# A change to a kernel

A Trainium2 kernel in raw Bass. Each change is traced through the code before it is run; then its result is given, and at the end why.

## The inputs

From the reference program:

~~~python
D_MODEL = 1024
BATCH = 1
SEQ = 2048
DEPTH = 1
MIX_WIDTH = D_MODEL
ATTN_WIDTH = MIX_WIDTH // 2
SSM_WIDTH = MIX_WIDTH - ATTN_WIDTH
N_ATTN_HEADS = 4
ATTN_HEAD_DIM = ATTN_WIDTH // (2 * N_ATTN_HEADS)
ATTN_VALUE_DIM = 2 * ATTN_HEAD_DIM
Q_BLOCK = 128
SSM_GROUP = 16
N_SSM_GROUPS = SSM_WIDTH // SSM_GROUP
SSM_STATE = 64
DT_MIN = 1e-3
DT_MAX = 1e-1
N_EXPERT_GROUPS = 4
EXPERTS_PER_GROUP = 8
N_EXPERTS = N_EXPERT_GROUPS * EXPERTS_PER_GROUP
TOP_K_INNER = 2
EXPERT_FF = 512
MOE_BLOCK = 128
IN_COLS = 3 * ATTN_WIDTH + SSM_WIDTH
RMS_EPS = 1e-6
kernel_name = "hymba_diffattn_s5_hiermoe_block"
~~~

The reference program's inputs, by name, type and shape:

~~~text
x: float32 [1, 2048, 1024]
norm_attn: float32 [1, 1024]
w_in: float32 [1, 1024, 2048]
lambda_q1: float32 [1, 64]
lambda_k1: float32 [1, 64]
lambda_q2: float32 [1, 64]
lambda_k2: float32 [1, 64]
attn_subln: float32 [1, 128]
ssm_lam_re: float32 [1, 32, 64]
ssm_lam_im: float32 [1, 32, 64]
ssm_log_dt: float32 [1, 32]
ssm_b_re: float32 [1, 32, 64, 16]
ssm_b_im: float32 [1, 32, 64, 16]
ssm_c_re: float32 [1, 32, 16, 64]
ssm_c_im: float32 [1, 32, 16, 64]
ssm_d: float32 [1, 32, 16]
w_glu: float32 [1, 512, 512]
b_glu: float32 [1, 512]
ssm_norm: float32 [1, 512]
w_out: float32 [1, 1024, 1024]
norm_moe: float32 [1, 1024]
w_router_group: float32 [1, 1024, 4]
b_router_group: float32 [1, 4]
w_router_expert: float32 [1, 1024, 32]
b_router_expert: float32 [1, 32]
w_gate: float32 [1, 32, 1024, 512]
w_up: float32 [1, 32, 1024, 512]
w_down: float32 [1, 32, 512, 1024]
norm_final: float32 [1024]
~~~

## The kernel

This version passes the check below. Parts that the changes do not touch are left out, as marked.

~~~python
from contextlib import ExitStack, contextmanager
import math
import numpy as np
import concourse.bass as bass
import concourse.mybir as mybir
F32 = mybir.dt.float32
I32 = mybir.dt.int32
F32R = mybir.dt.float32r
ALU = mybir.AluOpType
ACT = mybir.ActivationFunctionType
AX = mybir.AxisListType
P = 128
SEQ = 2048
D = 1024
KT = D // P
NT = SEQ // P
HEADS = 4
HD = 64
VD = 128
# ... lines 20 to 22 left out
NS = 64
CH = 8
NCH = SEQ // CH
GB = 8
NB = NG // GB
BANK = 512
EPS = 1e-6
SLOPES = [2.0 ** (-8.0 * (h + 1) / HEADS) for h in range(HEADS)]
# ... lines 31 to 38 left out
KSLOTS = 5
# ... lines 40 to 43 left out
def phase_semaphores(nc):
    taken = []
    def sem(name):
        taken.append(nc.alloc_semaphore(name=name))
# ... lines 48 to 57 left out
        return self.nc.alloc_sbuf_tensor_at(name, shape, dt, offset=self.base + int(kib * self.KIB)), kib + size / self.KIB
class Row:
    def __init__(self, placed, kib, end):
        self.placed, self.kib, self.end = placed, kib, end
    def __call__(self, name, shape, dt=F32):
        tile, self.kib = self.placed(name, shape, math.ceil(self.kib * 32) / 32, dt)
        assert self.kib <= self.end, (name, self.kib, self.end)
        return tile
class Shared:
    def __init__(self, nc, sem):
        self.at = at = Placed(nc)
# ... lines 69 to 120 left out
def norm_project_prepare(nc, ident, r8, shared, a, d):
    V, UU, Q, K = 2, 3, 0, 1
    HB = 4
# ... lines 124 to 130 left out
    with ExitStack() as ctx:
        U = shared.U
        sb = Row(shared.at, 160, 206.5)
        at = lambda *args: shared.at(*args)[0]
        sem = ctx.enter_context(phase_semaphores(nc))
        bank = [ctx.enter_context(nc.psum_tensor(f"a_bank{i}", [P, BANK], F32)) for i in range(8)]
# ... lines 137 to 195 left out
        WITH_TILE = 2
# ... lines 197 to 200 left out
        with nc.Block() as block:
            @block.sync
            def _(sp):
# ... lines 204 to 269 left out
                first, later = slice(0, HB), slice(HB, GB)
# ... lines 271 to 293 left out
            def _(pool):
# ... lines 295 to 304 left out
                for half in range(2):
                    part = slice(half * NS, (half + 1) * NS)
# ... lines 307 to 330 left out
            def _(act):
# ... lines 332 to 340 left out
                def w_hi(slot, half, loaded):
                    act.wait_ge(raw_in[half], 16 * loaded)
                    act.activation(whi[:, slot, 4 * half:4 * half + 4], raw[half], ACT.Copy).then_inc(whi_done, 1)
                def rows_hi(i):
                    for h in range(2):
# ... lines 346 to 349 left out
                        act.activation(ht[:, 2 * (i % 4) + h, 0], bank[h][:], ACT.Copy).then_inc(hT_hi, 1)
                def out(n):
# ... lines 352 to 354 left out
                    act.activation(ev[:, n % 4], bank[4 + n % 3][:], ACT.Copy).then_inc(ev_done, 1)
# ... lines 356 to 370 left out
                def batch(b):
# ... lines 372 to 375 left out
                    act.activation(W1[:], v, ACT.Copy).then_inc(wT_used, 1)
                    act.activation(W2[:, :, 0:NS], v[:, :, NS:P], ACT.Copy).then_inc(wT_used, 1)
                    act.activation(W2[:, :, NS:P], v[:, :, 0:NS], ACT.Copy, scale=-1.0).then_inc(wT_used, 1)
                def hi_out(n):
# ... lines 380 to 390 left out
                    act.activation(qk_out[:, hi_slot(n)].bitcast(F32R), bank[4 + n % 3][:], ACT.Copy,
                                   scale=HD ** -0.5 / SLOPES[h] if is_q(n) else 1.0).then_inc(ev_done, 1)
                def parts_store(n):
# ... lines 394 to 396 left out
                    for part, s in enumerate((hi_slot(n), lo_slot(n))):
                        act.dma_start(d["qT" if is_q(n) else "kT"][part, h, :, t * BANK:(t + 1) * BANK], qk_out[:, s]).then_inc(shared.qk_stored[s], 16)
# ... lines 399 to 439 left out
            def _(dve):
                step = Step(dve, prep)
                s = lambda k: sm[:, k, :]
                def norm(i):
                    dve.wait_ge(sq_done, i + 1)
                    dve.tensor_scalar(rstd[:, i:i + 1], ss[:, i:i + 1], 1.0 / D, EPS, ALU.mult, ALU.add).then_inc(rstd_step, 1)
                    dve.wait_ge(sqrt_done, i + 1)
                    dve.reciprocal(rstd[:, i:i + 1], rstd[:, i:i + 1]).then_inc(rstd_step, 1)
# ... lines 448 to 512 left out
                def turn(src, out, cos, sin, t):
                    step(dve.tensor_tensor(out, src, cos, ALU.mult))
                    step(dve.tensor_tensor(t, src, sin, ALU.mult))
                    step(dve.tensor_tensor(out[:, 0], out[:, 0], t[:, 1], ALU.subtract))
                    step(dve.tensor_tensor(out[:, 1], out[:, 1], t[:, 0], ALU.add))
# ... lines 518 to 622 left out
                def prepare_at_unit(n):
                    b, part = WITH_TILE + (n - w_at_unit(WITH_TILE)) // 4, (n - w_at_unit(WITH_TILE)) % 4
# ... lines 625 to 677 left out
            def _(pe):
# ... lines 679 to 711 left out
                def rows(n):
# ... lines 713 to 770 left out
def s5_groups(nc, ident, r8, shared, a, d):
    NP = NG // 2
    with ExitStack() as ctx:
        U, M, Tb = shared.U, shared.taps, shared.tables
        Wb, Qb = shared.mats[:, :, 0], shared.mats[:, :, 1]
        sb, sb_low = Row(shared.at, 128, 144), Row(shared.at, 96, 112)
        sem = ctx.enter_context(phase_semaphores(nc))
        bank = [ctx.enter_context(nc.psum_tensor(f"b_bank{i}", [P, BANK], F32)) for i in range(8)]
# ... lines 779 to 792 left out
        with nc.Block() as block:
            @block.sync
            def _(sp):
# ... lines 796 to 807 left out
            def _(pool):
# ... lines 809 to 820 left out
            def _(dve):
                for p in range(NP):
# ... lines 823 to 839 left out
                    for e in range(2):
# ... lines 841 to 844 left out
                        dve.tensor_tensor_scan(z[:, p % 2, e], r8[:, G:G + 1].to_broadcast([P, NCH]), zi[:, p % 2, e], 0.0,
# ... lines 846 to 848 left out
            def _(act):
# ... lines 850 to 855 left out
                def regroup(p):
                    if p >= 3:
                        act.wait_ge(uT, p - 2)
                    act.activation(Ut[:, p % 3].rearrange("m e t c -> m t e c"),
                                   U[:, :, :, 2 * p * GC:2 * (p + 1) * GC].rearrange("m h j (e c) -> m (h j) e c", e=2),
                                   ACT.Copy).then_inc(regrouped, 1)
                regroup(0)
                regroup(1)
                for p in range(NP):
                    if p + 2 < NP:
                        regroup(p + 2)
                    if p == 6:
                        act.wait_ge(w_glu_in, 16)
                        act.activation(shared.w_glu_hi[:], shared.w_glu[:], ACT.Copy).then_inc(w_hi_done, 1)
# ... lines 870 to 872 left out
                    act.activation(Ug[:, p % 3], bank[p % 2][:].rearrange("p (g m) -> p g m", g=2), ACT.Copy).then_inc(ug_ready, 1)
# ... lines 874 to 878 left out
            def _(pe):
                def u_T(p):
# ... lines 881 to 883 left out
                    for e in range(2):
                        for h in range(2):
                            last = pe.transpose(bank[p % 2][:, e * NCH + h * P:e * NCH + (h + 1) * P],
                                                Ut[:, p % 3, e, CH * h:CH * (h + 1)].rearrange("m j c -> m (j c)"), ident[:])
# ... lines 888 to 902 left out
                def outputs(p):
# ... lines 904 to 912 left out
                    for e in range(2):
                        G = 2 * p + e
                        for h in range(2):
                            o = bank[6 + p % 2][:, e * NCH + h * P:e * NCH + (h + 1) * P]
                            ms = slice(h * P, (h + 1) * P)
# ... lines 918 to 930 left out
def s5_gate(nc, ident, ones, shared, srs, a, d):
    HALF = CH
    with ExitStack() as ctx:
        Y, ramp = shared.U, shared.ramp
        at = lambda *args: shared.at(*args)[0]
        sb = Row(shared.at, 188, 206.5)
        sem = ctx.enter_context(phase_semaphores(nc))
        bank = [ctx.enter_context(nc.psum_tensor(f"g_bank{i}", [P, BANK], F32)) for i in range(8)]
        yT, yT_hi, yT_lo = at("yT", [P, 4, SEQ], 32), at("yT_hi", [P, 4, SEQ], 96, F32R), at("yT_lo", [P, 4, SEQ], 64, F32R)
# ... lines 940 to 945 left out
        ssmT = at("ssmT", [P, 2, 4, BANK], 128)
# ... lines 947 to 951 left out
        act_before = lambda n: sum(by_act(i) for i in range(n))
# ... lines 953 to 955 left out
        part = lambda t, n: t[:].rearrange("p k (h m j) -> p k h m j", h=2, j=CH)[:, :, n // CH, :, n % CH]
        turned = lambda n: bank[n % 4][:].rearrange("p (k m) -> p k m", k=4)
        with nc.Block() as block:
            @block.sync
            def _(sp):
# ... lines 961 to 964 left out
                part_of = lambda name, part: d[name][part, 0].rearrange("(m p) t -> p m t", m=2)[:, :, 0:BANK]
                top, low = slice(0, HD), slice(HD, P)
                for rows, p in ((top, 0), (low, 1)):
                    sp.dma_start(shared.q[rows, 0], part_of("qT", p)).then_inc(shared.first_qk_in, 16)
                for p in range(2):
                    for rows in (top, low):
                        sp.dma_start(shared.k[rows, KSLOTS - 1, p], part_of("kT", p)).then_inc(shared.first_qk_in, 16)
# ... lines 972 to 977 left out
            def _(pool):
# ... lines 979 to 981 left out
                pool.iota(ti, pattern=[[1, SEQ]], base=-(SEQ - P), channel_multiplier=-1).then_inc(ramp_step, 1)
# ... lines 983 to 985 left out
                pool.affine_select(out=t, in_=t, pattern=[[-1, SEQ]], compare_op=ALU.is_ge,
                                   fill=-BIG, base=SEQ - P, channel_multiplier=1).then_inc(ramp_step, 1)
                pool.wait_ge(ramp_step, 3)
            @block.scalar
            def _(act):
                def columns(n):
                    act.wait_ge(yT_psum, n + 1)
                    if by_act(n):
                        act.activation(part(yT, n), turned(n), ACT.Copy).then_inc(yT_act, 1)
                        act.activation(part(yT_hi, n), turned(n), ACT.Copy).then_inc(hi_done, 1)
                    else:
                        act.wait_ge(yT_dve, dve_before(n + 1))
                        act.activation(part(yT_hi, n), part(yT, n), ACT.Copy).then_inc(hi_done, 1)
# ... lines 999 to 1002 left out
                for n in range(16):
# ... lines 1004 to 1006 left out
                    act.activation(sg[:, n % 2], bank[4 + n % 3][:], ACT.Sigmoid, bias=bg[:, n % 4:n % 4 + 1]).then_inc(sig_done, 1)
# ... lines 1008 to 1011 left out
            def _(dve):
                def columns(n):
                    if not by_act(n):
                        dve.wait_ge(yT_psum, n + 1)
                        dve.tensor_copy(part(yT, n), turned(n)).then_inc(yT_dve, 1)
                def columns_lo(n):
# ... lines 1018 to 1022 left out
                    dve.tensor_tensor(part(yT_lo, n), part(yT, n), part(yT_hi, n), ALU.subtract).then_inc(lo_done, 1)
# ... lines 1024 to 1029 left out
                for n in range(16):
                    t, oc = n // 4, n % 4
                    cols = slice(t * BANK, (t + 1) * BANK)
# ... lines 1033 to 1056 left out
                dve.tensor_scalar(srs[:], bank[7][:, 0:NT], 1.0 / SW, EPS, ALU.mult, ALU.add).then_inc(sum_used, 1)
                dve.wait_ge(sum_used, 1)
            @block.tensor
            def _(pe):
                def columns(n):
# ... lines 1062 to 1066 left out
                    for k in range(4):
                        last = pe.transpose(bank[n % 4][:, k * P:(k + 1) * P], Y[:, n // CH, n % CH, k * P:(k + 1) * P], ident[:])
# ... lines 1069 to 1077 left out
                for n in range(16):
                    t, oc = n // 4, n % 4
                    cols, out = slice(t * BANK, (t + 1) * BANK), slice(oc * P, (oc + 1) * P)
                    if n % 8 == 0:
                        pe.wait_ge(hi_done, HALF * (n // 8 + 1))
                        pe.wait_ge(lo_done, HALF * (n // 8 + 1))
                    if n >= 3:
                        pe.wait_ge(sig_done, n - 2)
                    for k in range(4):
                        pe.matmul(bank[4 + n % 3][:], wg_hi[:, k, out], yT_hi[:, k, cols], start=k == 0, stop=False)
                        pe.matmul(bank[4 + n % 3][:], wg_lo[:, k, out], yT_hi[:, k, cols], start=False, stop=False)
                        last = pe.matmul(bank[4 + n % 3][:], wg_hi[:, k, out], yT_lo[:, k, cols], start=False, stop=k == 3)
                    last.then_inc(glu_done, 1)
                    if n < 4:
                        columns(HALF + 2 * n)
                        columns(HALF + 2 * n + 1)
                    if n % 4 == 1 and t:
                        sums(t - 1)
# ... lines 1096 to 1123 stand in the diff
        v_in = [sem(f"v_in{i}") for i in range(2)]
        wo_in = sem("w_out_in")
        qk_done, scored, maxed, exped, inv_done, scale_step, mixed = (
            sem(n) for n in ("qk_done", "scored", "maxed", "exped", "inv_done", "scale_step", "mixed"))
        mapT, aT_ready, pv_chunk, o_used, o_sq = (sem(n) for n in ("mapT", "aT_ready", "pv_chunk", "o_used", "o_sq"))
        fin_dve, fin_act, fin_T, fin_out = (sem(n) for n in ("fin_dve", "fin_act", "fin_T", "fin_out"))
        with nc.Block() as block:
            @block.sync
            def _(sp):
# ... lines 1133 to 1172 stand in the diff
                        x0 = c * BANK + SEQ - P - P * i
# ... lines 1174 to 1180 stand in the diff
                    dve.tensor_reduce(nm[:, s], mx[:, s, :, 0:nch], AX.X, ALU.max, negate=True).then_inc(maxed, 1)
                def mix(u):
                    s, L = u % SLOTS, width(u)
                    dve.wait_ge(exped, 2 * (u + 1))
                    if u >= SLOTS:
                        dve.wait_ge(o_sq, u - SLOTS + 1)
                    dve.reciprocal(ri[:, s], rs[:, s]).then_inc(inv_done, 1)
# ... lines 1188 to 1208 stand in the diff
            @block.scalar
            def _(act):
                def exp(u, m):
# ... lines 1212 to 1218 stand in the diff
                    w = min(BANK, width(u) - c * BANK)
                    act.wait_ge(mapT, n + 1)
                    if n >= 2:
# ... lines 1222 to 1233 stand in the diff
                def root(h):
                    act.wait_ge(fin_dve, 3 * h + 1)
                    act.activation(oss[:, h % 2], oss[:, h % 2], ACT.Sqrt).then_inc(fin_act, 1)
                def finish(h):
                    for t in range(4):
# ... lines 1239 to 1266 stand in the diff
                        else:
                            pe.wait_ge(qk_in[i // GRP], 96 * (h if i == 0 else h + 1))
                    n = pairs_before[u] + c
                    w = min(BANK, width(u) - c * BANK)
# ... lines 1271 to 1279 stand in the diff
                    n = pairs_before[u] + c
                    if n >= 2:
                        pe.wait_ge(aT_ready, n - 1)
# ... lines 1283 to 1303 stand in the diff
                    for t in range(4):
# ... lines 1305 to 1329 stand in the diff
    under = lambda name: nc.alloc_sbuf_tensor_at(name, [P, KT, BANK], F32R, offset=nc.sbuf_base - KT * BANK * 4)
    with ExitStack() as ctx:
        hTl = under("h2T_lo")
        sb = lambda name, shape, dt=F32: ctx.enter_context(nc.sbuf_tensor(name, shape, dt))
        sem = ctx.enter_context(phase_semaphores(nc))
        bank = [ctx.enter_context(nc.psum_tensor(f"d_bank{i}", [P, BANK], F32)) for i in range(8)]
        woh, wol = sb("w_out_hi", [P, KT, D], F32R), sb("w_out_lo", [P, KT, D], F32R)
        wo_second = sb("w_out_second", [P, KT, BANK])
        hTh = under("h2T_hi")
        wo = (wo_first, wo_second)
        wo_in = sem("w_out_second_in")
        ssm = sb("ssmT_tile", [P, 2, 4, P])
        mh, ml = sb("mix_hi", [P, 2, KT, P], F32R), sb("mix_lo", [P, 2, KT, P], F32R)
        wr, wr2 = sb("w_router", [P, KT, W]), sb("w_router_parts", [P, KT, 2 * W], F32R)
        two, logits_T = sb("two_of_each", [2 * W, W]), sb("logits_T", [2 * W, BANK])
        br = sb("b_router", [P, W])
        gain = sb("gain_moe", [P, D])
# ... lines 1347 to 1355 left out
        quarter = [(slice(4 * q, 4 * q + 4), slice(c * BANK, (c + 1) * BANK)) for c in range(2) for q in range(2)]
# ... lines 1357 to 1362 left out
        GR = 4
        of = lambda t: slice(t % GR * P, (t % GR + 1) * P)
# ... lines 1365 to 1367 left out
        with nc.Block() as block:
            @block.sync
            def _(sp):
# ... lines 1371 to 1379 left out
                sp.dma_start(gain[:], a["norm_moe"].to_broadcast([P, D])).then_inc(gain_in, 16)
                sp.dma_start(wr[:, :, 0:NEG], a["w_router_group"][0].rearrange("(p k) n -> p k n", k=KT)).then_inc(wr_in, 16)
                sp.dma_start(wr[:, :, NEG:W], a["w_router_expert"][0].rearrange("(p k) n -> p k n", k=KT)).then_inc(wr_in, 16)
                sp.dma_start(br[:, 0:NEG], a["b_router_group"].to_broadcast([P, NEG])).then_inc(wr_in, 16)
                sp.dma_start(br[:, NEG:W], a["b_router_expert"].to_broadcast([P, NE])).then_inc(wr_in, 16)
# ... lines 1385 to 1401 left out
            def _(pool):
                const.fill(pool, ones)
            @block.scalar
            def _(act):
                def mix_hi(i):
                    if i >= 2:
                        act.wait_ge(mm_done, 2 * (i - 1))
                    act.activation(mh[:, i % 2, 0:4], oT[:, :, i * P:(i + 1) * P], ACT.Copy).then_inc(mh_done, 1)
                    act.wait_ge(ssm_in[i % 2], 16 * (i // 2 + 1))
                    act.activation(mh[:, i % 2, 4:KT], ssm[:, i % 2], ACT.Copy).then_inc(mh_done, 1)
                act.activation(srs[:], srs[:], ACT.Sqrt).then_inc(ssm_root, 1)
                mix_hi(0)
                for n, (ks, cols) in enumerate(quarter):
# ... lines 1415 to 1417 left out
                    act.activation(woh[:, ks, cols], wo[n // 2][:, ks], ACT.Copy).then_inc(woh_done, 1)
                act.wait_ge(wr_in, 64)
                act.activation(wr2[:, :, 0:W], wr[:], ACT.Copy).then_inc(wr2_hi, 1)
                act.wait_ge(wol_done, 4)
                def h2_hi(t):
                    for h in range(2):
# ... lines 1424 to 1426 left out
                        act.activation(hTh[:, 4 * h:4 * h + 4, of(t)], bank[4 + h][:].rearrange("p (k t) -> p k t", k=4), ACT.Copy
                                       ).then_inc(hTh_done, 1)
                def logits_out(g):
# ... lines 1430 to 1432 left out
                    cols = slice(0, size(g) * P)
                    act.activation(logits_T[:, cols], bank[6][0:2 * W, cols], ACT.Copy).then_inc(lgT_out, 1)
                for i in range(NT):
# ... lines 1436 to 1438 left out
                    act.activation(junk[:], x1[:, i % 2], ACT.Square, accum_out=ss[:, i:i + 1]).then_inc(sq_done, 1)
                    act.wait_ge(rstd_step, 2 * i + 1)
                    act.activation(ss[:, i:i + 1], ss[:, i:i + 1], ACT.Sqrt).then_inc(root, 1)
# ... lines 1442 to 1449 left out
            def _(dve):
                def h2_lo(t):
                    for h in range(2):
                        dve.wait_ge(hTh_done, 2 * t + h + 1)
                        dve.tensor_tensor(hTl[:, 4 * h:4 * h + 4, of(t)], bank[4 + h][:].rearrange("p (k t) -> p k t", k=4),
                                          hTh[:, 4 * h:4 * h + 4, of(t)], ALU.subtract).then_inc(hTl_done, 1)
# ... lines 1456 to 1460 left out
                def mix_lo(i):
                    dve.wait_ge(mh_done, 2 * i + 1)
                    dve.tensor_tensor(ml[:, i % 2, 0:4], oT[:, :, i * P:(i + 1) * P], mh[:, i % 2, 0:4], ALU.subtract).then_inc(ml_done, 1)
# ... lines 1464 to 1466 left out
                for n, (ks, cols) in enumerate(quarter):
# ... lines 1468 to 1472 left out
                dve.reciprocal(srs[:], srs[:]).then_inc(ssm_rms, 1)
                dve.wait_ge(ssm_rms, 1)
                dve.tensor_tensor(two[:], ident[0:2 * W, 0:W], ident[0:2 * W, W:2 * W], ALU.add).then_inc(two_set, 1)
                dve.wait_ge(wr2_hi, 1)
                dve.tensor_tensor(wr2[:, :, W:2 * W], wr[:], wr2[:, :, 0:W], ALU.subtract).then_inc(wr2_lo, 1)
                for i in range(NT):
# ... lines 1479 to 1481 left out
                    for h in range(2):
                        cols = slice(h * BANK, (h + 1) * BANK)
# ... lines 1484 to 1493 left out
                    dve.tensor_scalar(ss[:, i:i + 1], ss[:, i:i + 1], 1.0 / D, EPS, ALU.mult, ALU.add).then_inc(rstd_step, 1)
                    dve.wait_ge(root, i + 1)
                    dve.reciprocal(ss[:, i:i + 1], ss[:, i:i + 1]).then_inc(rstd_step, 1)
# ... lines 1497 to 1516 left out
            def _(pe):
                def h2_T(t):
                    pe.wait_ge(h2_done, t + 1)
                    for h in range(2):
                        if t:
                            pe.wait_ge(hTl_done, 2 * t + h - 1)
                        for k in range(4):
                            last = pe.transpose(bank[4 + h][:, k * P:(k + 1) * P], h2[:, t % 2, 4 * h + k:D:KT], ident[:])
# ... lines 1525 to 1548 left out
                def last_router():
                    pe.wait_ge(hTh_done, 2 * NT)
                    for k in range(KT):
                        pe.matmul(bank[0][:, 0:2 * W], hTh[:, k, of(NT - 1)], wr2[:, k], start=k == 0, stop=False)
                    pe.wait_ge(hTl_done, 2 * NT)
                    for k in range(KT):
                        last = pe.matmul(bank[0][:, 0:2 * W], hTl[:, k, of(NT - 1)], wr2[:, k], start=False, stop=k == KT - 1)
                    last.then_inc(lg_done, 1)
                for i in range(NT):
                    pe.wait_ge(mh_done, 2 * i + 2)
                    pe.wait_ge(ml_done, 2 * i + 2)
                    for h in range(2):
                        cols = slice(h * BANK, (h + 1) * BANK)
# ... lines 1562 to 1582 left out
class RouteConstants:
    def __init__(self, nc, ctx, sem):
        sb = lambda name, shape, dt=F32: ctx.enter_context(nc.sbuf_tensor(name, shape, dt))
# ... lines 1586 to 1589 left out
    def fill(self, pool, ones):
        ints = self.count[:].bitcast(I32)
        pool.iota(ints[:, 0:NT], pattern=[[P, NT]], base=0, channel_multiplier=1).then_inc(self.step, 1)
        pool.iota(ints[:, NT:NT + 1], pattern=[[1, 1]], base=SEQ, channel_multiplier=1).then_inc(self.step, 1)
# ... lines 1594 to 1607 left out
def route(nc, ident, ones, logits, const, ids, gate_ids, meta, store, a, d):
    W = NEG + NE
    with ExitStack() as ctx:
        sb = lambda name, shape, dt=F32: ctx.enter_context(nc.sbuf_tensor(name, shape, dt))
        sem = ctx.enter_context(phase_semaphores(nc))
        bank = [ctx.enter_context(nc.psum_tensor(f"r_bank{i}", [P, BANK], F32)) for i in range(4)]
# ... lines 1614 to 1643 left out
        with nc.Block() as block:
            @block.sync
            def _(sp):
                for w in range(2):
                    for i in range(2):
                        sp.dma_start(raw[w][:, halves[i]], store.source(a, w, slice(0, 1), i)).then_inc(w_in[w][i], 16)
                sp.wait_ge(gates_done, 1)
                sp.dma_start(d["gates"][0:2 * SEQ].rearrange("(t p k) o -> p t (k o)", p=P, k=2), gates[:]).then_inc(gates_st, 16)
                sp.wait_ge(gates_st, 16)
            @block.gpsimd
            def _(pool):
                for i in range(2):
                    pool.dma_start(raw[2][:, halves[i]], store.source(a, 2, slice(0, 1), i)).then_inc(w_in[2][i], 16)
                pool.memset(store.out[:], 0.0).then_inc(primed, 1)
                pool.wait_ge(primed, 1)
                pool.dma_start(d["x1"][SEQ:SEQ + P], store.out[:]).then_inc(store.out_st, 16)
                pool.dma_start(d["h2"][SEQ:SEQ + P], store.out[:]).then_inc(spare_st, 16)
                pool.dma_start(d["gates"][2 * SEQ:].rearrange("(p k) o -> p (k o)", k=2), store.out[:, 0:2]).then_inc(spare_st, 16)
# ... lines 1662 to 1669 left out
            def _(act):
                def split_hi(w, i):
                    act.wait_ge(w_in[w][i], 16)
                    act.activation(whi[w][:, halves[i]], raw[w][:, halves[i]], ACT.Copy).then_inc(hi_done[w], 1)
                act.wait_ge(exp_in, 1)
                act.activation(gex[:], gex[:], ACT.Exp).then_inc(exp_done, 1)
                split_hi(0, 0)
                act.wait_ge(exp_in, 3)
                act.activation(eex[:], eex[:], ACT.Exp).then_inc(exp_done, 1)
                act.activation(p2[:], p2[:], ACT.Exp).then_inc(exp_done, 1)
# ... lines 1680 to 1684 left out
            def _(pe):
# ... lines 1686 to 1705 left out
            def _(dve):
# ... lines 1707 to 1763 left out
                for k in range(2):
# ... lines 1765 to 1770 left out
                    for h in range(2):
                        ts = slice(8 * h, 8 * h + 8)
# ... lines 1773 to 1775 left out
                        dve.tensor_tensor(at_row[:, k, ts], every(count[:], P), along(place[:, k, 0, ts], P), ALU.is_equal).then_inc(slots_ready, 1)
                        dve.tensor_tensor(at_block[:, k, ts], is_block[:], along(pair[:, k, ts], NBLK), ALU.mult).then_inc(slots_ready, 1)
# ... lines 1778 to 1791 left out
class ExpertStore:
    def __init__(self, nc, ctx, sem):
        sb = lambda name, shape, dt=F32: ctx.enter_context(nc.sbuf_tensor(name, shape, dt))
# ... lines 1795 to 1798 left out
        self.out, self.spare = sb("rows_out", [P, D]), sb("spare", [P, 4])
# ... lines 1800 to 1812 left out
    def source(self, a, w, e, i):
        k = FF // P if w == 2 else KT
        return a[("w_gate", "w_up", "w_down")[w]][0, e].rearrange("o (p k) n -> p (o k n)", k=k)[:, self.halves[i]]
def experts(nc, ident, ones, ids, gate_ids, meta, store, a, d):
    with ExitStack() as ctx:
        sb = lambda name, shape, dt=F32: ctx.enter_context(nc.sbuf_tensor(name, shape, dt))
        sem = ctx.enter_context(phase_semaphores(nc))
        bank = [ctx.enter_context(nc.psum_tensor(f"m_bank{i}", [P, BANK], F32)) for i in range(7)]
# ... lines 1821 to 1835 left out
        with nc.Block() as block:
# ... lines 1837 to 1840 left out
            def load(eng, w, e, i):
                eng.dma_start(raw[w][:, halves[i]], store.source(a, w, bass.ds(e, 1), i)).then_inc(w_in[w][i], 16)
            @block.sync
            def _(sp):
# ... lines 1845 to 1853 left out
            def _(pool):
# ... lines 1855 to 1895 left out
            def _(act):
                def split_hi(w, order, i):
                    act.wait_ge(w_in[w][i], 16 * order + 16)
                    act.activation(whi[w][:, halves[i]], raw[w][:, halves[i]], ACT.Copy).then_inc(hi_done[w], 1)
                def rows_hi(h, want):
                    act.wait_ge(xT_psum, want)
                    act.activation(xh[:, 4 * h:4 * h + 4], XT[h][:].rearrange("p (k t) -> p k t", k=4), ACT.Copy).then_inc(xh_done, 1)
                def hidden_hi(want):
                    act.wait_ge(hT_psum, want)
                    act.activation(hh[:], HT[:].rearrange("p (k t) -> p k t", k=FT), ACT.Copy).then_inc(hh_done, 1)
                def out_half(h, b):
# ... lines 1907 to 1910 left out
                    act.activation(out[:, h * BANK:(h + 1) * BANK], DN[h][:], ACT.Copy, scale=gate[:, 0:1]).then_inc(d_used, 1)
# ... lines 1912 to 1914 left out
                first, second = place(act, 0), place(act, 1)
# ... lines 1916 to 1953 left out
            def _(dve):
# ... lines 1955 to 1976 left out
                first, second = place(dve, 0), place(dve, 1)
# ... lines 1978 to 2004 left out
            def _(pe):
# ... lines 2006 to 2023 left out
                def down(b, order):
# ... lines 2025 to 2028 left out
                    for h in range(2):
                        part = lambda k: slice(k * D + h * BANK, k * D + (h + 1) * BANK)
# ... lines 2031 to 2071 left out
def finish(nc, a, d, out):
    R = 6
    with ExitStack() as ctx:
        sb = lambda name, shape, dt=F32: ctx.enter_context(nc.sbuf_tensor(name, shape, dt))
# ... lines 2076 to 2083 left out
        with nc.Block() as block:
            @block.sync
            def _(sp):
# ... lines 2087 to 2093 left out
            def _(act):
# ... lines 2095 to 2110 left out
            def _(dve):
# ... lines 2112 to 2122 left out
def hybrid_layer(nc, a, out):
# ... lines 2124 to 2134 left out
    with ExitStack() as ctx:
        sem = ctx.enter_context(phase_semaphores(nc))
        ident = ctx.enter_context(nc.sbuf_tensor("ident", [P, P], F32))
        r8 = ctx.enter_context(nc.sbuf_tensor("r8", [P, NG], F32))
        ident_step = sem("ident_step")
        with nc.Block() as block:
            @block.gpsimd
            def _(pool):
# ... lines 2143 to 2149 left out
        with nc.Block() as block:
            @block.vector
            def _(dve):
# ... lines 2153 to 2155 left out
        shared = Shared(nc, sem)
# ... lines 2157 to 2161 left out
        with nc.sbuf_tensor("attn_T", [P, HEADS, SEQ], F32) as oT, nc.sbuf_tensor("w_out_first", [P, KT, BANK], F32) as wo:
# ... lines 2163 to 2195 left out
~~~

## The check

Each version is built for the chip and then run in the instruction-level simulator with its race detector on. The run must end, and the outputs must be finite and agree with the reference within bounds. A version can fail by a data race, a semaphore race, a deadlock, NaN or inf, wrong values, a read of memory that it has not written, or a refusal by the build. The simulator fills memory that was never written with NaN and refuses most reads of bytes that still belong to an earlier tile.

## Change 1, to the kernel above

~~~diff
--- before.py
+++ after.py
@@ -1096,28 +1096,61 @@
                 sums(3)
 def attention(nc, ident, ones, shared, oT, wo, a, d):
     UN = HEADS * NT
-    SLOTS = 3
+    SLOTS = 8
     GRP = 4
-    width = lambda u: (u % NT + 1) * P
-    chunks_of = lambda u: (u % NT + 1 + GRP - 1) // GRP
+    RISE, FALL = range(0, NT, 2), range(NT - 1, 0, -2)
+    PAIR = NT + 1
+    units = [(0, i) for i in RISE]
+    for h in range(HEADS - 1):
+        for f, r in zip(FALL, RISE):
+            units += [(h, f), (h + 1, r)]
+    units += [(HEADS - 1, i) for i in FALL]
+    first, last = len(RISE), UN - len(FALL)
+    for u in (first, last - 2):
+        units[u], units[u + 1] = units[u + 1], units[u]
+    at_unit = {unit: u for u, unit in enumerate(units)}
+    head, tile = [h for h, _ in units], [i for _, i in units]
+    width = lambda u: (tile[u] + 1) * P
+    chunks_of = lambda u: (tile[u] + 1 + GRP - 1) // GRP
     pairs_before = [0]
     for u in range(UN):
         pairs_before.append(pairs_before[-1] + chunks_of(u))
-    NORM_AT = [(h + 1) * NT + 4 for h in range(HEADS - 1)]
+    turn_at = [u + (4 if first <= u < last - 4 else 3) for u in range(UN)]
+    turned_before = lambda n: sum(t < n for t in turn_at)
+    late_at = lambda n: [(u, c) for u in range(UN) if turn_at[u] == n for c in range(chunks_of(u))]
+    rise_at, fall_at = (49, 46, 41, 34, 12, 1, 21, 34), (0, 16, 30, 42, 0, 8, 16, 20)
+    def place_of(u):
+        if u < first:
+            return rise_at[u]
+        if u >= last:
+            return fall_at[u - last]
+        p = (u - first) // 2
+        rising = head[u] == p // len(RISE) + 1
+        return p % 3 * PAIR + (0 if rising else PAIR - tile[u] - 1)
+    head_end = [at_unit[h, 1] for h in range(HEADS)]
+    NORM_AT = [head_end[h] + 6 for h in range(HEADS - 1)]
+    HEAD_T_AT = [n + 2 for n in NORM_AT]
+    slot_of = list(range(KSLOTS))
+    for m in range(KSLOTS, HEADS * GRP):
+        h, c = m // GRP, m % GRP
+        slot_of.append(slot_of[GRP * (h - 1) + GRP - c] if c else slot_of[GRP * (h - 2)])
     with ExitStack() as ctx:
         at = lambda *args: shared.at(*args)[0]
         sb = Row(shared.at, 200, 206.5)
         sem = ctx.enter_context(phase_semaphores(nc))
         bank = [ctx.enter_context(nc.psum_tensor(f"c_bank{i}", [P, BANK], F32)) for i in range(8)]
-        q_of = lambda c: shared.q[:, c]
-        k_of = lambda n, part: shared.k[:, KSLOTS - 1 - n % KSLOTS, part]
+        q_more = at("q_parts_more", [P, 2, BANK], 196)
+        q_of = lambda h, c: shared.q[:, slot_of[GRP * h + c]] if slot_of[GRP * h + c] < GRP else q_more[:]
+        k_of = lambda h, c, part: shared.k[:, KSLOTS - 1 - slot_of[GRP * h + c], part]
         ramp = shared.ramp
-        S = at("scores", [P, SLOTS, 2, SEQ], 52)
+        S = at("scores", [P, 2, 3 * PAIR + 1, P], 52)
+        Sf = S[:].rearrange("p m t k -> p m (t k)")
+        of = lambda u, m, c0, c1: Sf[:, m, place_of(u) * P + c0:place_of(u) * P + c1]
         v = at("v_head0", [P, NT, VD], 104), at("v_head1", [P, NT, VD], 176)
         mx, nm, rs = sb("max_part", [P, SLOTS, 2, 4]), sb("neg_max", [P, SLOTS, 2]), sb("row_sum", [P, SLOTS, 2])
         ri, c2 = sb("row_inv", [P, SLOTS, 2]), sb("map2_scale", [P, SLOTS, 1])
-        aT = at("map_T", [P, 2, BANK], 100)
-        o = at("o_head", [P, 2, NT, VD], 184)
+        aT = at("map_T", [P, 2, BANK], 192)
+        o = nc.alloc_sbuf_tensor_at("o_head0", [P, NT, VD], F32, offset=nc.sbuf_base - (KT * BANK + SEQ) * 4), at("o_head1", [P, NT, VD], 184)
         oss = sb("o_sumsq", [P, 2, NT])
         neg_lam, gain = shared.lam[:, 0:1], shared.lam[:, 1:2]
         qk_in = [sem(f"qk_in{c}") for c in range(4)]
@@ -1133,40 +1166,43 @@
                 top, low = slice(0, HD), slice(HD, P)
                 def source(name, part, h, c):
                     return d[name][part, h].rearrange("(m p) t -> p m t", m=2)[:, :, c * BANK:(c + 1) * BANK]
-                def load_q(h, c):
+                def load_qk(h, c):
                     for rows, part in ((top, 0), (low, 1)):
-                        sp.dma_start(q_of(c)[rows], source("qT", part, h, c)).then_inc(qk_in[c], 16)
-                def load_k(h, c):
+                        sp.dma_start(q_of(h, c)[rows], source("qT", part, h, c)).then_inc(qk_in[c], 16)
                     for part in range(2):
                         for rows in (top, low):
-                            sp.dma_start(k_of(4 * h + c, part)[rows], source("kT", part, h, c)).then_inc(qk_in[c], 16)
-                def load_v(h):
-                    sp.dma_start(v[h % 2][:], d["v"].rearrange("(t p) c -> p t c", p=P)[:, :, h * VD:(h + 1) * VD]
+                            sp.dma_start(k_of(h, c, part)[rows], source("kT", part, h, c)).then_inc(qk_in[c], 16)
+                def load_v(h, ts):
+                    sp.dma_start(v[h % 2][:, ts], d["v"].rearrange("(t p) c -> p t c", p=P)[:, ts, h * VD:(h + 1) * VD]
                                  ).then_inc(v_in[h % 2], 16)
-                load_v(0)
-                for c in range(1, 4):
-                    load_q(0, c)
-                    load_k(0, c)
+                early, late = slice(0, GRP), slice(GRP, NT)
+                load_v(0, early)
+                for c in range(1, GRP):
+                    load_qk(0, c)
+                    if c == 1:
+                        load_v(0, late)
+                load_qk(1, 0)
                 sp.dma_start(wo[:], a["w_out"][0].rearrange("(k p) n -> p k n", p=P)[:, :, 0:BANK]).then_inc(wo_in, 16)
-                for h in range(1, HEADS):
-                    for c in range(4):
-                        sp.wait_ge(qk_done, 2 * pairs_before[NT * (h - 1) + GRP * (c + 1)])
-                        load_q(h, c)
-                        if c == 0:
-                            load_k(h, 0)
-                        if c == 1:
-                            if h >= 2:
-                                sp.wait_ge(pv_chunk, pairs_before[NT * (h - 1)])
-                            load_v(h)
-                    for c in range(1, 4):
-                        load_k(h, c)
+                load_v(1, late)
+                load_v(1, early)
+                for h in range(HEADS - 1):
+                    for c in range(1, GRP):
+                        sp.wait_ge(qk_done, 2 * pairs_before[at_unit[h, GRP * (GRP - c) + 1] + 1])
+                        load_qk(h + 1, c)
+                    if h + 2 < HEADS:
+                        sp.wait_ge(qk_done, 2 * pairs_before[head_end[h] + 1])
+                        load_qk(h + 2, 0)
+                        sp.wait_ge(pv_chunk, pairs_before[at_unit[h, GRP + 1] + 1])
+                        load_v(h + 2, late)
+                        sp.wait_ge(pv_chunk, pairs_before[head_end[h] + 1])
+                        load_v(h + 2, early)
                 sp.wait_ge(wo_in, 16)
             @block.vector
             def _(dve):
                 def score(u):
-                    h, i, s = u // NT, u % NT, u % SLOTS
-                    if u >= SLOTS:
-                        dve.wait_ge(mapT, pairs_before[u - SLOTS + 1])
+                    h, i, s = head[u], tile[u], u % SLOTS
+                    if turned_before(u):
+                        dve.wait_ge(mapT, pairs_before[turned_before(u)])
                     L, nch = width(u), chunks_of(u)
                     for c in range(nch):
                         w = min(BANK, L - c * BANK)
@@ -1174,7 +1210,7 @@
                         n = pairs_before[u] + c
                         for m in range(2):
                             dve.wait_ge(qk_done, 2 * n + m + 1)
-                            dve.tensor_tensor_reduce(S[:, s, m, c * BANK:c * BANK + w], bank[2 * (n % 2) + m][:, 0:w],
+                            dve.tensor_tensor_reduce(of(u, m, c * BANK, c * BANK + w), bank[2 * (n % 2) + m][:, 0:w],
                                                      ramp[:, x0:x0 + w], SLOPES[h], -BIG, ALU.add, ALU.max,
                                                      mx[:, s, m, c:c + 1]).then_inc(scored, 1)
                     dve.wait_ge(scored, 2 * pairs_before[u + 1])
@@ -1188,21 +1224,21 @@
                     dve.wait_ge(inv_done, u + 1)
                     dve.scalar_tensor_tensor(c2[:, s], rs[:, s, 0:1], neg_lam, ri[:, s, 1:2], ALU.mult, ALU.mult).then_inc(scale_step, 1)
                     dve.wait_ge(scale_step, u + 1)
-                    dve.scalar_tensor_tensor(S[:, s, 0, 0:L], S[:, s, 1, 0:L], c2[:, s, 0:1], S[:, s, 0, 0:L],
+                    dve.scalar_tensor_tensor(of(u, 0, 0, L), of(u, 1, 0, L), c2[:, s, 0:1], of(u, 0, 0, L),
                                              ALU.mult, ALU.add).then_inc(mixed, 1)
                 def norm(h):
-                    dve.wait_ge(o_sq, NT * (h + 1))
+                    dve.wait_ge(o_sq, head_end[h] + 1)
                     dve.tensor_scalar(oss[:, h % 2], oss[:, h % 2], 1.0 / VD, EPS, ALU.mult, ALU.add).then_inc(fin_dve, 1)
                     dve.wait_ge(fin_act, h + 1)
                     dve.reciprocal(oss[:, h % 2], oss[:, h % 2]).then_inc(fin_dve, 1)
                     dve.wait_ge(fin_dve, 3 * h + 2)
                     r = oss[:, h % 2].rearrange("p (t o) -> p t o", o=1).to_broadcast([P, NT, VD])
-                    dve.tensor_tensor(o[:, h % 2], o[:, h % 2], r, ALU.mult).then_inc(fin_dve, 1)
-                for n in range(UN + 1):
+                    dve.tensor_tensor(o[h % 2][:], o[h % 2][:], r, ALU.mult).then_inc(fin_dve, 1)
+                for n in range(UN + 2):
                     if n < UN:
                         score(n)
-                    if n >= 1:
-                        mix(n - 1)
+                    if n >= 2:
+                        mix(n - 2)
                     if n in NORM_AT:
                         norm(NORM_AT.index(n))
                 norm(HEADS - 1)
@@ -1212,7 +1248,7 @@
                     s, L = u % SLOTS, width(u)
                     if m == 0:
                         act.wait_ge(maxed, u + 1)
-                    act.activation(S[:, s, m, 0:L], S[:, s, m, 0:L], ACT.Exp, bias=nm[:, s, m:m + 1],
+                    act.activation(of(u, m, 0, L), of(u, m, 0, L), ACT.Exp, bias=nm[:, s, m:m + 1],
                                    accum_out=rs[:, s, m:m + 1]).then_inc(exped, 1)
                 def evacuate(u, c):
                     n = pairs_before[u] + c
@@ -1222,12 +1258,12 @@
                         act.wait_ge(pv_chunk, n - 1)
                     act.activation(aT[:, n % 2, 0:w], bank[4 + n % 2][:, 0:w], ACT.Copy).then_inc(aT_ready, 1)
                 def rows_out(u):
-                    h, i = u // NT, u % NT
+                    h, i = head[u], tile[u]
                     act.wait_ge(inv_done, u + 1)
                     act.wait_ge(pv_chunk, pairs_before[u + 1])
                     if i == 0 and h >= 2:
                         act.wait_ge(fin_T, 4 * (h - 1))
-                    act.activation(o[:, h % 2, i], bank[6 + u % 2][:, 0:VD], ACT.Copy, scale=ri[:, u % SLOTS, 0:1]).then_inc(o_used, 1)
+                    act.activation(o[h % 2][:, i], bank[6 + u % 2][:, 0:VD], ACT.Copy, scale=ri[:, u % SLOTS, 0:1]).then_inc(o_used, 1)
                     if u:
                         act.wait_ge(o_sq, u)
                     act.activation(bank[6 + u % 2][:, 0:VD], bank[6 + u % 2][:, 0:VD], ACT.Square, scale=ri[:, u % SLOTS, 0:1], accum_out=oss[:, h % 2, i:i + 1]).then_inc(o_sq, 1)
@@ -1239,28 +1275,28 @@
                         act.wait_ge(fin_T, 4 * h + t + 1)
                         act.activation(oT[:, h, t * BANK:(t + 1) * BANK], bank[4 + t % 2][:], ACT.Copy,
                                        scale=gain).then_inc(fin_out, 1)
-                for n in range(1, UN + 2):
-                    late = chunks_of(n - 2) if n >= 2 else 0
+                for n in range(1, turn_at[-1] + 1):
+                    late = late_at(n)
                     if n <= UN:
                         exp(n - 1, 0)
-                    for c in range(min(late, 2)):
-                        evacuate(n - 2, c)
-                    if n <= UN:
+                    for j, (u, c) in enumerate(late):
+                        evacuate(u, c)
+                        if j == min(len(late), 2) - 1 and n <= UN:
+                            exp(n - 1, 1)
+                        if c == chunks_of(u) - 1:
+                            rows_out(u)
+                    if not late and n <= UN:
                         exp(n - 1, 1)
-                    for c in range(2, late):
-                        evacuate(n - 2, c)
-                    if n >= 2:
-                        rows_out(n - 2)
                     if n in NORM_AT:
                         root(NORM_AT.index(n))
-                    if n - 1 in NORM_AT:
-                        finish(NORM_AT.index(n - 1))
+                    if n in HEAD_T_AT:
+                        finish(HEAD_T_AT.index(n))
                 root(HEADS - 1)
                 finish(HEADS - 1)
             @block.tensor
             def _(pe):
                 def qk(u, c):
-                    h, i = u // NT, u % NT
+                    h, i = head[u], tile[u]
                     if c == 0 and i % GRP == 0:
                         if u == 0:
                             pe.wait_ge(shared.first_qk_in, 96)
@@ -1271,9 +1307,9 @@
                     if n >= 2:
                         pe.wait_ge(scored, 2 * (n - 1))
                     for m in range(2):
-                        qt, out = q_of(i // GRP)[:, m, i % GRP * P:(i % GRP + 1) * P].bitcast(F32R), bank[2 * (n % 2) + m][:, 0:w]
-                        pe.matmul(out, qt, k_of(4 * h + c, 0)[:, m, 0:w].bitcast(F32R), start=True, stop=False)
-                        pe.matmul(out, qt, k_of(4 * h + c, 1)[:, m, 0:w].bitcast(F32R), start=False, stop=True).then_inc(qk_done, 1)
+                        qt, out = q_of(h, i // GRP)[:, m, i % GRP * P:(i % GRP + 1) * P].bitcast(F32R), bank[2 * (n % 2) + m][:, 0:w]
+                        pe.matmul(out, qt, k_of(h, c, 0)[:, m, 0:w].bitcast(F32R), start=True, stop=False)
+                        pe.matmul(out, qt, k_of(h, c, 1)[:, m, 0:w].bitcast(F32R), start=False, stop=True).then_inc(qk_done, 1)
                 def turn(u, c):
                     if c == 0:
                         pe.wait_ge(mixed, u + 1)
@@ -1283,21 +1319,21 @@
                     w = min(BANK, width(u) - c * BANK) // P
                     for b in range(w):
                         last = pe.transpose(bank[4 + n % 2][:, b * P:(b + 1) * P],
-                                            S[:, u % SLOTS, 0, c * BANK + b * P:c * BANK + (b + 1) * P], ident[:])
+                                            of(u, 0, c * BANK + b * P, c * BANK + (b + 1) * P), ident[:])
                     last.then_inc(mapT, 1)
                 def pv(u, c):
-                    h, n = u // NT, pairs_before[u] + c
+                    h, i, n = head[u], tile[u], pairs_before[u] + c
                     w = min(BANK, width(u) - c * BANK) // P
                     pe.wait_ge(aT_ready, n + 1)
-                    if c == 0 and u % NT == 0:
-                        pe.wait_ge(v_in[h % 2], 16 * (h // 2 + 1))
+                    if c == 0 and i == 0:
+                        pe.wait_ge(v_in[h % 2], 32 * (h // 2 + 1))
                     if c == 0 and u >= 2:
                         pe.wait_ge(o_used, u - 1)
                         pe.wait_ge(o_sq, u - 1)
                     for b in range(w):
                         kt = GRP * c + b
                         last = pe.matmul(bank[6 + u % 2][:, 0:VD], aT[:, n % 2, b * P:(b + 1) * P], v[h % 2][:, kt],
-                                         start=kt == 0, stop=kt == u % NT)
+                                         start=kt == 0, stop=kt == i)
                     last.then_inc(pv_chunk, 1)
                 def head_T(h):
                     pe.wait_ge(fin_dve, 3 * (h + 1))
@@ -1305,25 +1341,25 @@
                         if t >= 2:
                             pe.wait_ge(fin_out, 4 * h + t - 1)
                         for b in range(4):
-                            last = pe.transpose(bank[4 + t % 2][:, b * P:(b + 1) * P], o[:, h % 2, 4 * t + b], ident[:])
+                            last = pe.transpose(bank[4 + t % 2][:, b * P:(b + 1) * P], o[h % 2][:, 4 * t + b], ident[:])
                         last.then_inc(fin_T, 1)
                     pe.wait_ge(fin_out, 4 * h + 4)
-                for n in range(UN + 2):
+                for n in range(turn_at[-1] + 1):
                     new = chunks_of(n) if n < UN else 0
-                    late = chunks_of(n - 2) if n >= 2 else 0
-                    for c in range(min(new, 1)):
-                        qk(n, c)
-                    for c in range(max(new - 1, late)):
-                        if c + 1 < new:
-                            qk(n, c + 1)
-                        if c < late:
-                            turn(n - 2, c)
-                            if c:
-                                pv(n - 2, c - 1)
+                    late = late_at(n)
+                    if new:
+                        qk(n, 0)
+                    for j in range(max(new - 1, len(late))):
+                        if j + 1 < new:
+                            qk(n, j + 1)
+                        if j < len(late):
+                            turn(*late[j])
+                            if j:
+                                pv(*late[j - 1])
                     if late:
-                        pv(n - 2, late - 1)
-                    if n - 1 in NORM_AT:
-                        head_T(NORM_AT.index(n - 1))
+                        pv(*late[-1])
+                    if n in HEAD_T_AT:
+                        head_T(HEAD_T_AT.index(n))
                 head_T(HEADS - 1)
 def out_projection(nc, ident, ones, oT, wo_first, srs, logits, const, a, d):
     W = NEG + NE
~~~

### Trace

1. Hunks in order.
 - Hunk 1: new unit order (`units`, `head`, `tile`), `turn_at`, `place_of`, `slot_of`, `NORM_AT`, `HEAD_T_AT`. `SLOTS` is 8. `S` becomes 52 tiles wide. `q_more` is new, `aT` moves to 192, and `o` is split in two.
 - Hunk 2: `sp` loads `q`/`k` together, `v` in two parts, with new `qk_done` and `pv_chunk` waits; `score` waits `mapT` by `turned_before`.
 - Hunks 3 and 4: `of(u, …)` addressing, `norm` waits `head_end`, `mix(n - 2)`.
 - Hunks 5 to 7: ACT `exp`, `rows_out`, and the ACT loop by `late_at`, with `finish` at `HEAD_T_AT`.
 - Hunks 8 to 10: PE `qk`, `turn`, `pv`, `head_T` and the PE loop.

2. Unit order by hand. `units` 0..7 are (0,0),(0,2)..(0,14). Pairs follow from 8: (0,15),(1,0), then (0,13),(1,2), to (0,1) at 22 and (1,14) at 23. Then (1,15) is 24, (2,0) is 25, (1,13) is 26, (2,2) is 27. `first` = 8 and `last` = 56; the swap makes u=8 (1,0), u=9 (0,15), u=54 (3,14), u=55 (2,1). So `head_end` = [22, 38, 55, 63], `NORM_AT` = [28, 44, 61], `HEAD_T_AT` = [30, 46, 63]. `turn_at` is u+3 for u<8, u+4 for 8..51, u+3 from 52; units 51 and 52 both fall at 55, and 11 has none. The order stays monotone, so pair numbering holds.

3. Do places in `S` overlap live maps? Early ranges: u0 [49,50), u1 [46,49), u2 [41,46), u3 [34,41), u4 [12,21), u5 [1,12), u6 [21,34), u7 [34,49). u7 covers u1..u3; at n=7 `turned_before(7)` = 4, so `mapT` waits for u0..u3. u9 at [1,17) needs u4 and u5 turned: `turn_at` 7 and 8, both below 9. u10 at [20,34) needs u6, turned at 9. u12 at [39,51) needs u7, turned at 10. Steady state: pair p reuses pair p-3, whose later unit 2p+3 turns at 2p+7, below 2p+8. These close on `dve.wait_ge(mapT, pairs_before[turned_before(u)])`.

4. Space. `S` takes 2*52*128*4 B = 52 KiB, from 52 to 104, where `v_head0` starts. `o_head1` is 184..192, `aT` 192..196, `q_more` 196..200; the Row starts at 200 and its arrays total under 1 KiB per partition against 6.5. `o_head0` lies 24 to 16 KiB below `nc.sbuf_base`; if `oT` and `wo` lie directly below it, as their allocation order suggests, those bytes are `oT[:, 3]`, written only by `finish(3)`, after head 2 is consumed. No conflict found.

5. Are `q`/`k` slots reloaded too soon? `slot_of`: m=5 gives 3, 6 gives 2, 7 gives 1, 8 gives 0. `load_qk(1, 1)` takes slot 3 after `qk_done` passes (0,13), the last reader of chunk 3. It is needed at (1,4), u=13, behind u=10. `load_qk(2, 0)` follows `head_end[0]`, the last reader of slot 0. `v` late tiles wait for (h,5)'s `pv`, early tiles for (h,1)'s; `v_in` is waited at 32, the full sum of two DMAs, which is the total the Trainium skill's DMA page requires before all data counts as landed. Ordered.

6. Do the statistics slots survive? `mx`, `nm`, `rs` for u reuse u-8; step 3's `mapT` wait at score(u) covers at least u-5, whose `mix` and exps are done. `ri` is held by `dve.wait_ge(o_sq, u - SLOTS + 1)`. Closed.

7. Norm of head 0. DVE reaches `norm(0)` at n=28, after `score(28)` and `mix(26)`, and waits `o_sq` >= 23, supplied by `rows_out(22)` at ACT trip 26. That needs `mix(22)` at DVE trip 24, already issued. It then waits `fin_act`, from `root(0)` at the end of ACT trip 28; ACT gets there with `evacuate(24, …)`, whose `mix(24)` was at DVE trip 26. Norm finishes and `fin_dve` reaches 3.

8. Now `rows_out` of a head that reuses `o[0]`. Question: where is `fin_T` raised relative to the wait?
```
if i == 0 and h >= 2:
    act.wait_ge(fin_T, 4 * (h - 1))
```
The first such unit is (2,0), u=25, with `turn_at` 29. ACT trip 29: `late_at(29)` = [(25, 0)]. ACT runs `exp(28, 0)`, `evacuate(25, 0)`, `exp(28, 1)`, then `rows_out(25)`, which waits `fin_T` >= 4.

9. The only increments of `fin_T` are in `head_T`: four for head 0, called on PE by `if n in HEAD_T_AT`, so at the tail of trip 30. On PE before that tail:
 - Trip 29: `turn(25, 0)` and `pv(25, 0)`. The latter needs `aT_ready` from `evacuate(25, 0)`, which precedes `rows_out(25)` on ACT, so it passes.
 - Trip 30: unit 30 is (1,9), three chunks; `late_at(30)` is unit 26, (1,13), four chunks. Write N for `pairs_before[26]`. `turn(26, 0)` and `turn(26, 1)` need `aT_ready` of N-1 and N, both reached after `evacuate(25, 0)`. Then `pv(26, 0)` does `pe.wait_ge(aT_ready, n + 1)`, that is N+1.

10. The increment to N+1 comes from `evacuate(26, 0)`, in ACT trip 30, after `rows_out(25)` in ACT's program. ACT stands at `fin_T` >= 4, and PE stands at `pv(26, 0)`, ahead of `head_T(0)`. ACT's queue is strict FIFO, and the skill's TensorE reordering pulls only LDWEIGHTS ahead; matmuls and the following transposes stay in program order. Nothing else raises either semaphore.

11. Could PE's `qk` calls break the tie? They come before, between or after these waits in the same stream and raise only `qk_done`. DVE cannot help: `mixed` for 26 is already given, and DVE raises neither `aT_ready` nor `fin_T`. The cycle does not depend on timing. The same pattern repeats for (3,0), u=41, turned at 45, against `head_T(1)` at 46.

12. In the unchanged order the wait was harmless: head 2 began at u=32 and its `rows_out` ran at trip 34, while `head_T(0)` ran at trip 21. The new interleave starts head 2 three units after head 0 ends, while `head_end[h] + 6` plus 2 puts the transpose eight trips after.

13. Remaining places, briefly. The `j == min(len(late), 2) - 1` placement emits `exp(n - 1, 1)` once per trip, and `if not late` covers n=1, 2 and 11. PE banks 4 and 5 in `head_T` follow the last `pv`, which waited `aT_ready`. `oss[:, h % 2]` is held by the same `fin_T` wait. No earlier race or illegal operand appears.

14. Weighing: the cycle of steps 8 to 10 is certain on every schedule, and nothing before it was found open. The forecast is that the run stops inside attention, with ACT waiting on `fin_T` and PE waiting on `aT_ready`, a deadlock.

Verdict before the run: it deadlocks (chance of passing: 3 in 100).

### Result

The version deadlocked.

~~~text
DeadlockException: Deadlock detected!
simulate(): machine quiescent with 10 timeline(s) still parked — deadlock:
  Core 0: PE waits for ACT, ACT waits for PE.
  The program has branches, so an instruction said to be still to come may never run.
  Core 0: PE is stuck at I-9353 (EventSemaphore, just before kernel.py:1335): aT_ready (Sem133) is 65 and must be >= 66. ACT I-7686 (Activation, kernel.py:1259) would add 1, but comes 4 instructions after I-7679, where ACT is stuck; 94 more instructions would add to it.
  Core 0: ACT is stuck at I-7679 (Activation, kernel.py:1266): fin_T (Sem139) is 0 and must be >= 4. PE I-9383 (Matmult, kernel.py:1344) would add 1, but comes 24 instructions after I-9353, where PE is stuck; 15 more instructions would add to it.
  Core 0: PL is stuck at I-10808 (EventSemaphore, just before kernel.py:50): barrier_Pool_Activation_PE_DVE_SP_gather (Sem96) is 0 and must be >= 4. ACT I-10799 (Drain, just after kernel.py:1276) would add 1, but comes 401 instructions after I-7679, where ACT is stuck; 47 more instructions would add to it.
  Core 0: DVE is stuck at I-6579 (EventSemaphore, just before kernel.py:1213): mapT (Sem132) is 67 and must be >= 69. PE I-9362 (Matmult, kernel.py:1321) would add 1, but comes 8 instructions after I-9353, where PE is stuck; 92 more instructions would add to it.
  Core 0: SP is stuck at I-5935 (DMACopy, kernel.py:1171): qk_done (Sem125) is 156 and must be >= 174. PE I-9401 (Matmult, kernel.py:1312) would
~~~

## Trying a fix

Steps 8 to 10 found it: ACT's `fin_T` 0 of 4 is `rows_out(25)`, PE's `aT_ready` 65 of 66 is `pv(26, 0)`. `head_T(h)` must finish before trips 29 and 45, so both `NORM_AT` and `HEAD_T_AT` move two trips earlier, mending the (3,0) repeat too.

~~~diff
--- before.py
+++ after.py
@@ -1129,5 +1129,5 @@
         return p % 3 * PAIR + (0 if rising else PAIR - tile[u] - 1)
     head_end = [at_unit[h, 1] for h in range(HEADS)]
-    NORM_AT = [head_end[h] + 6 for h in range(HEADS - 1)]
+    NORM_AT = [head_end[h] + 4 for h in range(HEADS - 1)]
     HEAD_T_AT = [n + 2 for n in NORM_AT]
     slot_of = list(range(KSLOTS))
~~~

`NORM_AT` becomes [26, 42, 59] and `HEAD_T_AT` [28, 44, 61]. `head_T` and `finish` now precede `rows_out(25)` and `rows_out(41)`. The new risk is a norm too early: units 22, 38 and 55 turn at 26, 42 and 58, and each `rows_out` precedes `root` on ACT, while `norm` follows the `score` that PE needs. No space changes. A fault hidden later in attention remains the main doubt. Chance of passing: 88 in 100.

The patched version passed the check.

The run confirms the one-line patch; it was not run on a chip. It cures the fault: `finish(0)` ends in trip 28, ahead of the reuse wait, and the line moves (3,0) clear too. It gives up slack: `norm(0)` and `norm(1)` now fall in the trip of the `rows_out` they await.

## Why change 1 failed

A reuse wait can pass only if the increments that bring its semaphore to the awaited count can be made without an instruction queued behind the wait. Before the change, `head_T(0)` and `finish(0)` came thirteen trips ahead of the first such wait.

A chip would hang too (not run): the Trainium skill's PSUM page makes ScalarE's queue strict FIFO and keeps matmuls in program order, and the code gives no other increment.

The trace in hindsight. The forecast was right, and steps 8 to 10 decided it. Recounted: N is 65, unit 30 has three chunks, (3,0) is u=41, and the old trips are 21 and 34. The failing run did not reach the second cycle, at the end of step 11; the patched version ran past that wait. Step 4's placement of `o_head0` over `oT[:, 3]` was a stated guess about allocation order, and its space check did not see the left-out `Shared` lines; the patched version keeps these placements and passed. Step 3 did not test the `fall_at` places; by the printed numbers they hold, for example u=58 at [30,42) after u=54, turned at 57.

To carry over. When a change reorders units but keeps a buffer-reuse wait, compare the trip at which one engine meets the wait with the trip at which the other issues the increment. Then check whether that other engine first waits, directly or through a third engine, on something behind the blocked instruction.
